# A change to a kernel

A Trainium2 kernel in raw Bass. Each change is traced through the code before it is run; then its result is given, and at the end why.

## The inputs

From the reference program:

~~~python
D_MODEL = 1024
BATCH = 1
SEQ = 512
DEPTH = 1
DEC_BATCH = 8
DEC_SEQ = 4
PAST_LEN = 4096
PAGE_SIZE = 128
HEAD_DIM = 64
NSA_HEADS = 8
NSA_KV_GROUPS = 2
NSA_REP = NSA_HEADS // NSA_KV_GROUPS
NSA_N_BRANCH = 3
CMP_BLOCK = 32
CMP_STRIDE = 16
CMP_SPAN = CMP_BLOCK // CMP_STRIDE
CMP_HIDDEN = 128
SEL_BLOCK = 64
N_SEL = 16
NSA_WINDOW = 512
BLOCKS_PER_PAGE = PAGE_SIZE // SEL_BLOCK
DIL_CONFIGS = ((128, 1), (512, 4), (2048, 16))
N_DIL_GROUPS = 3
DIL_HEADS = 8
SGU_CHUNK = 128
SGU_GROUPS = 8
SGU_WIDTH = SGU_GROUPS * HEAD_DIM
D_FF = 4 * D_MODEL
N_BRANCHES = 3
NSA_Q_W = NSA_HEADS * HEAD_DIM
NSA_KV_W = NSA_KV_GROUPS * HEAD_DIM
DIL_W = DIL_HEADS * HEAD_DIM
COL_SPLITS = (NSA_Q_W, 2 * NSA_N_BRANCH * NSA_KV_W, NSA_N_BRANCH * NSA_HEADS, 3 * N_DIL_GROUPS * DIL_W, 2 * SGU_WIDTH, N_BRANCHES * D_MODEL)
D_IN = sum(COL_SPLITS)
SPLIT_POINTS = tuple(int(c) for c in np.cumsum(COL_SPLITS)[:-1])
BLOCK_Q = 128
SEL_Q_BLOCK = 32
FORCED_SCORE = 1e4
RMS_EPS = 1e-6
~~~

The reference program's inputs, by name, type and shape:

~~~text
x_prompt: float32 [1, 512, 1024]
x_sample: float32 [8, 4, 1024]
cache_cmp_kv: float32 [320, 1, 128, 2, 2, 64]
cache_sel_kv: float32 [320, 1, 128, 2, 2, 64]
cache_win_kv: float32 [8, 1, 512, 2, 2, 64]
cache_dil1_kv: float32 [8, 1, 128, 2, 8, 64]
cache_dil2_kv: float32 [8, 1, 512, 2, 8, 64]
cache_dil3_kv: float32 [8, 1, 2048, 2, 8, 64]
page_table: int32 [8, 32]
norm_mix_g: float32 [1, 1024]
w_in: float32 [1, 1024, 10008]
cmp_pe: float32 [1, 2, 32, 64]
cmp_w1: float32 [1, 2, 2048, 128]
cmp_b1: float32 [1, 2, 128]
cmp_w2: float32 [1, 2, 128, 64]
sgu_ln_g: float32 [1, 512]
sgu_ln_b: float32 [1, 512]
sgu_w: float32 [1, 8, 128, 128]
sgu_b: float32 [1, 8, 128]
w_branch_a: float32 [1, 512, 1024]
w_branch_b: float32 [1, 512, 1024]
w_branch_c: float32 [1, 512, 1024]
w_out: float32 [1, 1024, 1024]
norm_mlp_g: float32 [1, 1024]
w_up: float32 [1, 1024, 4096]
w_down: float32 [1, 4096, 1024]
norm_final_g: float32 [1024]
~~~

## The kernel

This version passes the check below. Parts that the changes do not touch are left out, as marked.

~~~python
from contextlib import ExitStack
import numpy as np
import concourse.bass as bass
from concourse import mybir
F32 = mybir.dt.float32
I32 = mybir.dt.int32
ALU = mybir.AluOpType
ACT = mybir.ActivationFunctionType
AX = mybir.AxisListType
P = 128
D = 1024
KD = D // P
SEQ = 512
B = 8
S = 4
NS = B * S
NT = SEQ + NS
HT = NT // 2
# ... lines 19 to 22 left out
DH = 64
G = 2
R = 4
SCALE = DH ** -0.5
# ... lines 27 to 37 left out
GELU_C = 0.7978845608028654
GELU_A = 0.044715
RMS_EPS = 1e-6
LN_EPS = 1e-5
RING = 9
UNIT = KD * P
# ... lines 44 to 47 left out
C_EPS = C_ONE + P
# ... lines 49 to 67 left out
def shape_constants():
# ... lines 69 to 73 left out
    for at, d in ((C_MC, 1), (C_M4, 4), (C_M16, 16)):
# ... lines 75 to 85 left out
    at = np.arange(P)
# ... lines 87 to 108 left out
    r[:, R_SGU:R_SGU + NS] = (b[:, None] == (np.arange(NS) // S)[None, :]) & (
        s[:, None] <= (np.arange(NS) % S)[None, :])
    return c, r
U_V = 0
U_U = U_V + 4
# ... lines 114 to 120 stand in the diff
def weight_stream(w_in, w_a, w_b, w_c, w_out, w_up, w_down):
    w = np.zeros((N_UNITS, P, UNIT), np.float32)
    def cols(m, c):
        return m[:, c].reshape(-1, P, len(c)).transpose(1, 0, 2)
    def unit(u, m, c):
        w[u].reshape(P, KD, P)[:, :, :len(c)] = cols(m, c)
# ... lines 127 to 132 left out
    at = 1304 + 4608
# ... lines 134 to 136 left out
    for i in range(4):
        w[U_V + i] = v[:, 2 * i:2 * i + 2].reshape(P, UNIT)
    for p in range(4):
        for n in range(9):
            unit(U_DIL + 9 * p + n, w_in, 1304 + n * 512 + P * p + np.arange(P))
# ... lines 142 to 157 stand in the diff
        unit(U_UP + j, w_up, P * j + np.arange(P))
    for j in range(8):
        m = cols(w_down, P * j + np.arange(P))
# ... lines 161 to 184 left out
class Chain:
    def __init__(self, eng, sem):
        self.eng, self.sem, self.n, self.base, self.per = eng, sem, 0, 0, 0
    def on(self, eng):
        self.eng = eng
        return self
    def link(self, ins):
        self.n += 1
        ins.then_inc(self.sem, 1)
        self.wait()
    def count(self, ins):
        self.n += 1
        ins.then_inc(self.sem, 1)
    def wait(self):
        at = self.base + self.n
        hold(self.eng, self.sem, at)
    def enter(self, turn, per):
        self.start, self.per, self.base = self.n, per, turn * per
# ... lines 203 to 206 left out
        self.base = 0
MET = [None, 32]
def hold(eng, sem, value):
    if not isinstance(value, int):
        eng.wait_ge(*MET)
    eng.wait_ge(sem, value)
def trunk(nc, t):
    ctx = ExitStack()
    with ctx:
        def sb(name, shape, stack=ctx, dt=F32):
            return stack.enter_context(nc.sbuf_tensor(name, shape, dt))
        def sem(name):
            return ctx.enter_context(nc.semaphore(name))
        banks = [ctx.enter_context(nc.psum_tensor(f"bank{i}", [P, 512], F32)) for i in range(8)]
# ... lines 221 to 223 left out
        hT = sb("hT", [P, KD, NT])
        oaT = sb("oaT", [P, R, NT])
        obT = sb("obT", [P, 4, NT])
        ocT = sb("ocT", [P, 4, NT])
# ... lines 228 to 230 left out
        bgate = sb("bgate", [P, 2, 3])
        ident = con[:, C_ID:C_ID + P]
        ones = con[:, C_ONE:C_ONE + P]
# ... lines 234 to 240 stand in the diff
        def ring_slot(wr, u):
            return wr[:, u % RING, :]
        class Track:
            put = 0
        bulk = [("dil3", b) for b in range(B)] + [("dil2", b) for b in range(B)] \
            + [("dil1", b) for b in range(B)] + [("win", b) for b in range(B)]
        sent = {"n": 0}
        def bulk_copies(eng, n):
            for name, b in bulk[sent["n"]:sent["n"] + n]:
                src, dst = t["cache_" + name], t["new_" + name]
                w, c = src.shape[1], src.shape[2]
                n_el = (w - S) * c
                if sent["n"] and sent["n"] % 2 == 0:
                    eng.wait_ge(sm["bulk_done"], 16 * sent["n"])
# ... lines 255 to 262 left out
        def load_units(sp, wr, u0, n):
            for u in range(u0, u0 + n):
                if u >= RING:
                    sp.wait_ge(sm["w_used"], u - RING + 1)
                sp.dma_start(ring_slot(wr, u), t["w"][u]).then_inc(w_landed[u % RING], 16)
        def unit_landed(eng, u, turn=0, per=0):
# ... lines 269 to 280 left out
        xk = sb("xk", [P, KD * NT], pc)
        xT = xk[:, :].rearrange("p (k q) -> p k q", k=KD)
# ... lines 283 to 286 left out
        p1 = ExitStack()
# ... lines 288 to 339 left out
        def rms_act(act, ch, src, sqb, n, rstd, squares=True):
# ... lines 341 to 798 left out
        def att_dve(dve, ch, turn, base, widths, nsa, masks, gate=None):
# ... lines 800 to 871 left out
        s_xa = sem("chunk_joined")
# ... lines 873 to 1185 left out
        s_dr = sem("dil_tile_copied")
# ... lines 1187 to 1303 left out
        for gg in range(2):
# ... lines 1305 to 1308 left out
        for gg in range(2):
# ... lines 1310 to 1317 left out
        p4 = ExitStack()
# ... lines 1319 to 1325 left out
        imp = sb("imp", [P, NSEG + 1], p4)
        score = [sb(f"score{i}", [P, NB], p4) for i in range(2)]
        part = sb("part", [P, NB], p4)
        best = sb("best", [P, 8], p4)
# ... lines 1330 to 1335 stand in the diff
        LQ = GB * 3 * 136
        lq = [w1f[:, LQ * i:LQ * i + LQ].rearrange("p (j g c) -> p j g c", j=GB, g=3)
# ... lines 1338 to 1343 stand in the diff
        s_w = sem("window_scores_ready")
        s_wr = sem("window_scores_read")
        s_s = sem("sel_scores_ready")
        s_sr = sem("sel_scores_read")
        s_a = sem("cmp_scores_ready")
# ... lines 1349 to 1352 left out
        s_imr = sem("importance_read")
# ... lines 1354 to 1368 left out
        s_dp = sem("dil_probs_ready")
        s_dt = sem("dil_probsT_written")
        s_dc = sem("dil_probsT_read")
# ... lines 1372 to 1375 left out
        def quad_landed(eng, n):
            for who in range(2):
                got = sum(quad_shares(m)[who] for m in range(n % NQ, n + 1, NQ))
                if quad_shares(n)[who]:
                    eng.wait_ge(s_ql[n % NQ][who], 16 * got)
        def quad_read(eng, n):
            name, gg, c = QUADS[n]
            if name == "win_k":
                eng.wait_ge(s_w, gg + 1)
            elif name == "sel":
                eng.wait_ge(s_s, 8 * gg + c + 1)
            elif name == "sel_v":
                eng.wait_ge(s_e, 10 * gg + c + 1)
# ... lines 1389 to 1394 left out
        def load_quad(eng, engine, who, n):
# ... lines 1396 to 1413 left out
            if name == "win_k":
                src = t["win_k"][b].rearrange("j p n -> p j n")
            elif name == "win_v":
                src = t["win_v"][b].rearrange("j p c n -> p j (c n)")
            elif name == "dil_v":
                src = t["dil_v"][b, :, c, :].rearrange("j p n -> p j n")
            elif c == 0:
                src = t["dil_k0"][b].rearrange("j p n -> p j n")
            else:
                src = t["dil_k12"][b, (c - 1) // 2, (c - 1) % 2].rearrange("j p n -> p j n")
# ... lines 1424 to 1518 left out
        def sel_act(act, gg, c):
            act.wait_ge(s_s, 8 * gg + c + 1)
            act.activation(T[gg][:, 512 * c:512 * c + 512], banks[4 + c % 2][:, :],
                           ACT.Copy).then_inc(s_sr, 1)
# ... lines 1523 to 1543 left out
        def sel_exp_act(act, gg):
            act.wait_ge(s_sm, gg + 1)
            act.activation(T[gg][:, 0:T_NEW + S], T[gg][:, 0:T_NEW + S], ACT.Exp, scale=SCALE,
                           bias=mt[:, gg, 1:2], accum_out=dn[:, gg, 1:2])
            act.activation(T[gg][:, T_NEW + S:T_CMP], T[gg][:, T_NEW + S:T_CMP], ACT.Exp, scale=SCALE,
                           bias=mt[:, gg, 2:3], accum_out=dn[:, gg, 2:3]).then_inc(s_se, 1)
# ... lines 1550 to 1572 left out
        def dil_exp_act(act, gg):
            act.wait_ge(s_dm, gg + 1)
            act.activation(TD[gg][:, :], TD[gg][:, :], ACT.Exp, scale=SCALE, bias=md[:, gg:gg + 1],
                           accum_out=dd[:, gg:gg + 1]).then_inc(s_de, 1)
        def dil_probs_dve(dve, ch, gg):
            dve.wait_ge(s_de, gg + 1)
            ch.link(dve.reciprocal(dd[:, gg:gg + 1], dd[:, gg:gg + 1]))
            dve.tensor_scalar(TD[gg][:, :], TD[gg][:, :], dd[:, gg:gg + 1], None,
                              ALU.mult).then_inc(s_dp, 1)
# ... lines 1582 to 1587 left out
        def flip_pe(pe, gg, k):
            at = 10 * gg + k
            if k in (0, 8, 9):
                pe.wait_ge(s_sp, 3 * gg + (1, 2, 3)[(0, 8, 9).index(k)])
# ... lines 1592 to 1598 stand in the diff
                last = pe.transpose(banks[4 + at % 3][0:m, P * i:P * i + P], T[gg][:, c0:c0 + m], ident)
            last.then_inc(s_ft, 1)
        def flip_act(act, gg, k):
            at = 10 * gg + k
            act.wait_ge(s_ft, at + 1)
            if at >= 3:
                act.wait_ge(s_e, at - 2)
            bank, to = banks[4 + at % 3], pT[:, at % 3, :]
            if k < 9:
                act.activation(to, bank[:, :], ACT.Copy).then_inc(s_fc, 1)
                return
            for i, (c0, m) in enumerate(turns_of(k)):
                last = act.activation(to[0:m, P * i:P * i + P], bank[0:m, P * i:P * i + P], ACT.Copy)
            last.then_inc(s_fc, 1)
# ... lines 1613 to 1641 left out
        def spread_pe(pe, gg):
            pe.wait_ge(s_om, gg + 1)
            pe.wait_ge(s_dc, gg + 1)
            pe.matmul(banks[1][:, 0:64], om[:, :], row[:, R_SPR:R_SPR + 64], start=True,
                      stop=True).then_inc(s_os, 1)
        def spread_act(act, gg):
            act.wait_ge(s_os, gg + 1)
            act.activation(oaT[:, :, SEQ + 16 * gg:SEQ + 16 * gg + 16],
                           banks[1][:, 0:64].rearrange("p (r t) -> p r t", r=R),
                           ACT.Copy).then_inc(s_or, 1)
        def dil_flip_pe(pe, gg):
            pe.wait_ge(s_dp, gg + 1)
            pe.wait_ge(s_dsr, 2)
# ... lines 1655 to 1660 stand in the diff
                                    TD[gg][:, P * c:P * c + m], ident)
            last.then_inc(s_dt, 1)
        def dil_flip_act(act, gg):
            act.wait_ge(s_dt, gg + 1)
            if gg:
                act.wait_ge(s_dvv, 10 * gg)
            for n in range(2):
                act.activation(pTD[:, 512 * n:512 * n + 512], banks[n][:, :], ACT.Copy)
            act.activation(pTD[:, 1024:1152], banks[2][:, 0:P], ACT.Copy)
            act.activation(pTD[0:12, 1152:1280], banks[2][0:12, P:2 * P], ACT.Copy).then_inc(s_dc, 1)
        def dil_values_pe(pe, gg, c):
            if c == 0:
                pe.wait_ge(s_dc, gg + 1)
# ... lines 1674 to 1693 left out
        def dil_spread_pe(pe, gg):
            pe.wait_ge(s_dom, gg + 1)
            pe.wait_ge(s_dc, gg + 1)
# ... lines 1697 to 1699 left out
            last.then_inc(s_dos, 1)
        def dil_spread_act(act, gg):
            act.wait_ge(s_dos, gg + 1)
# ... lines 1703 to 1708 stand in the diff
            def _(sp):
                def load_new(gg):
                    for g in range(3):
# ... lines 1712 to 1726 left out
            @block.gpsimd
            def _(pool):
                for n in range(len(QUADS)):
# ... lines 1730 to 1761 stand in the diff
                ch.count(dve.memset(imp[:, :], 0.0))
                ch.link(dve.memset(qb[:, :, :], 0.0))
                for g in range(G):
# ... lines 1765 to 1801 left out
            def _(pe):
                pe.wait_ge(s_qb, 1)
                cmp_pe(pe)
# ... lines 1805 to 1813 stand in the diff
                    flip_pe(pe, gg, 0)
                    flip_pe(pe, gg, 1)
                    if gg:
                        spread_pe(pe, 0)
                        dil_spread_pe(pe, 0)
                    dil_flip_pe(pe, gg)
# ... lines 1820 to 1827 stand in the diff
        pc.close()
        FACTORS = {1: ("A11", "B11"), 2: ("A12", "B21"), 3: ("S4", "B22"), 4: ("A22", "T4"),
                   5: ("S1", "T1"), 6: ("S2", "T2"), 7: ("S3", "T3")}
        ORDER = (1, 2, 6, 7, 4, 5, 3)
        SEVEN = {2: 1, 6: 2, 7: 3, 4: 4, 5: 6, 3: 7}
        ELEVEN = {2: 2, 6: 3, 7: 4, 4: 8, 5: 10, 3: 11}
        p6 = ExitStack()
        x6 = sb("x6", [P, KD, NT], p6)
        wr7 = sb("wring7", [P, 6, UNIT], p6)
        ws = sb("wsum", [P, 2, 3, 512], p6)
        u7 = sb("u7", [P, 5, HT], p6)
        th = sb("th", [P, 3, 4 * HT], p6)
        acc = sb("acc", [P, NT], p6)
        sqt = sb("sqt", [P, 2, NT], p6)
# ... lines 1842 to 1877 stand in the diff
            if units == 2:
# ... lines 1879 to 1900 stand in the diff
             "T4": cols_of(tm[:, 2, :], 4)}
        def input_sum(dve, b, n):
            out, x, y = {"T1": ("T1", "T3", "B11"), "T2": ("T2", "B22", "T1"),
                         "T3": ("T3", "B22", "T3"), "T4": ("T4", "B21", "T2")}[n]
            return dve.tensor_tensor(b[out], b[x], b[y], ALU.subtract)
        def weight_sum(dve, w, n):
            out, x, y, op = (("S1", "S3", "A22", ALU.add), ("S2", "S1", "A11", ALU.subtract),
                             ("S3", "A11", "S3", ALU.subtract), ("S4", "A12", "S2", ALU.subtract))[n]
            return dve.tensor_tensor(w[out], w[x], w[y], op)
        def product(pe, bank, w, b, k_tiles, first, last):
            for k in range(k_tiles):
                mm = pe.matmul(bank, w[:, P * k:P * k + P], b[:, k, :], start=first and k == 0,
                               stop=last and k == k_tiles - 1)
            return mm
        def made6(eng, at, n):
            if n == 3:
                eng.wait_ge(s_bu, at + 1)
            else:
                eng.wait_ge(s_bm, 6 * at + ORDER.index(n) + 1)
        def sum_of_squares_pe(pe, hf, bank, added, ready, done):
            c = slice(HT * hf, HT * hf + HT)
            pe.wait_ge(*added)
            pe.wait_ge(*ready)
            for m, q in enumerate((acc[:, c], sqt[:, 0, c], sqt[:, 1, c])):
                mm = pe.matmul(bank, ones, q, start=m == 0, stop=m == 2)
            mm.then_inc(done, 1)
        def residual_dve(dve, x, p, p1, scale, s_done, base, made, kept, s_last):
            u2, u3 = u7[:, 0, :], u7[:, 1, :]
            def add(out, a):
                if scale == 1.0:
                    ins = dve.tensor_tensor(out, a, out, ALU.add)
                else:
                    ins = dve.scalar_tensor_tensor(out=out, in0=a, scalar=scale, in1=out,
                                                   op0=ALU.mult, op1=ALU.add)
                ins.then_inc(s_done, 1)
            def read(n):
                dve.wait_ge(s_done, base + n)
# ... lines 1938 to 1949 left out
            dve.tensor_tensor(u2, p[6], p1, ALU.add).then_inc(s_done, 1)
            made(7)
            read(3)
            dve.tensor_tensor(u3, p[7], u2, ALU.add).then_inc(s_done, 1)
# ... lines 1954 to 1977 left out
        def squares_act(act, jp, st):
            for k in (2 * jp, 2 * jp + 1):
                if k >= 3:
                    act.wait_ge(s_xa, 5 * st + k - 2)
                act.activation(acc[:, :] if k == 0 else sqt[:, k % 2, :], x6[:, k, :],
                               ACT.Square).then_inc(s_xs, 1)
        def squares_dve(dve, jp, st):
            for k in (2 * jp, 2 * jp + 1):
                dve.wait_ge(s_xs, 6 * st + k + 1)
                if k:
                    if k > 1:
                        dve.wait_ge(s_xa, 5 * st + k - 1)
                    dve.tensor_tensor(acc[:, :], acc[:, :], sqt[:, k % 2, :], ALU.add
                                      ).then_inc(s_xa, 1)
        def tiles_of_x(jp):
            return [[x6[:, 2 * jp + a, HT * b:HT * b + HT] for b in range(2)] for a in range(2)]
# ... lines 1994 to 2158 stand in the diff
        s_rd = sem("up_product_read")
        s_at = sem("activation_tile_ready")
        flat_h = hT[:, :, :].rearrange("p k q -> p (k q)")
# ... lines 2162 to 2169 left out
        TB = {}
        for g in range(4):
            for name in ("B11", "T3", "B21", "B22"):
                TB[g, name] = cols_of(homes.pop(0), 4)
        for g in range(3):
            for name in ("T1", "T2", "T4"):
# ... lines 2176 to 2182 stand in the diff
            return {"A11": a11, "A12": a12, "S3": a21, "A22": a22, "S1": s[:, 0, :], "S2": s[:, 1, :],
                    "S4": s[:, 2, :]}
        def pair_landed(eng, v):
            for x in range(U7 + 2 * v, U7 + 2 * v + 2):
# ... lines 2187 to 2202 left out
        with nc.Block() as block:
            @block.sync
            def _(sp):
# ... lines 2206 to 2209 left out
                for hf in range(2):
                    for m in range(2 if hf == 0 else 4):
                        n = 4 if hf == 0 else 2
                        sp.wait_ge(sm["h_ready"], 3 * KD + KD * hf + n * m + n)
# ... lines 2214 to 2217 left out
            def _(act):
                def root(n, hf, bank):
                    act.wait_ge(sm["ss_ready"], 2 * n + hf)
                    act.activation(rstd[:, HT * hf:HT * hf + HT], bank[:, 0:HT], ACT.Sqrt,
                                   scale=1.0 / D, bias=con[:, C_EPS:C_EPS + 1]
# ... lines 2223 to 2225 left out
                for n, at in enumerate(FIRST):
                    act.wait_ge(s_pr, n + 1) if n < 3 else act.wait_ge(s_u7, 1)
                    act.activation(u7[:, at, :], first_bank(at), ACT.Relu).then_inc(s_ar, 1)
# ... lines 2229 to 2244 left out
            def _(dve):
# ... lines 2246 to 2268 left out
                def tile_sums(i):
                    b = {n: TB[i // 4, n][:, i % 4, :]
                         for n in ("B11", "T3", "B21", "B22", "T1", "T2", "T4")}
                    for n in ("T1", "T2", "T3", "T4"):
                        ins = input_sum(dve, b, n)
# ... lines 2274 to 2339 left out
                for jp in range(4):
# ... lines 2341 to 2347 left out
                    def made(n):
                        if n == 3:
                            dve.wait_ge(s_u7, 16 + 4 * jp + 4)
                        else:
                            dve.wait_ge(s_dp, DP + 6 * jp + ORDER.index(n) + 1)
# ... lines 2353 to 2358 left out
            def _(pe):
                pair_landed(pe, 0)
                for hf in range(2):
                    for k in range(KD):
                        pe.wait_ge(sm["h_ready"], KD + KD * hf + k + 1)
                        for u in range(2):
                            mm = pe.matmul(first_bank(2 * u + hf), wr7[:, (U7 + u) % 6, P * k:P * k + P],
# ... lines 2366 to 2369 left out
                for i in range(1, 16):
                    w = weight_tiles(i)
                    pair_landed(pe, i)
                    for o, n in enumerate(ORDER):
# ... lines 2374 to 2382 left out
                        if n in (6, 7, 3):
                            pe.wait_ge(s_wt, WT + 4 * (i - 1) + {6: 2, 7: 3, 3: 4}[n])
# ... lines 2385 to 2389 left out
                for jp in range(4):
                    for g in range(4):
# ... lines 2392 to 2394 left out
                        for o, n in enumerate(ORDER):
                            if g == 0:
                                if o == 1:
                                    pe.wait_ge(s_ar, kept(15 + jp))
                                elif o == 0 and jp < 2:
                                    pe.wait_ge(s_rd, up_read(14 + jp, 7))
                                elif o == 0:
                                    pe.wait_ge(s_dr, DR + 11 * (jp - 2) + 11)
                                elif jp == 0:
                                    pe.wait_ge(s_rd, up_read(15, SEVEN[ORDER[o - 1]]))
                                else:
                                    pe.wait_ge(s_dr, DR + 11 * (jp - 1) + ELEVEN[ORDER[o - 1]])
                            if jp == 0 and o == 0:
                                pe.wait_ge(s_at, at_sums(4 * g + 3))
                            if n in (6, 7, 3):
                                pe.wait_ge(s_wt, WT + 4 * (v - 1) + {6: 2, 7: 3, 3: 4}[n])
                            a, b = FACTORS[n]
                            mm = product(pe, prod_bank7(16 + jp, n), w[a], TB[g, b], 4, g == 0,
                                         g == 3)
                            if o == 6:
                                mm.then_inc(s_u7, 1)
                            elif g == 3:
                                mm.then_inc(s_dp, 1)
                            if v == 31 and n in (5, 3):
                                hf = 0 if n == 5 else 1
# ... lines 2420 to 2426 left out
                sp.wait_ge(sm["out_done"], 48 + 16 * 6)
                sp.wait_ge(sm["store_done"], 256)
                sp.wait_ge(sm["bulk_done"], 16 * sent["n"])
# ... lines 2430 to 2436 stand in the diff
       ("w1", (P, 2, 16, HID)), ("w2", (HID, 2, DH)), ("pe_t", (P, 2, 16)), ("b1", (HID, 2)),
       ("page_table", (1, B * PAGES)), ("cmp_pages", (320, P, 256)), ("sel_pages", (320, P, 256)),
       ("win_k", (B, P, 512)), ("win_v", (B, P, 4, P)), ("dil_k0", (B, P, 512)),
       ("dil_k12", (B, 4, 2, P, 512)), ("dil_v", (B, P, 9, 512)),
# ... lines 2441 to 2443 left out
def kernel(x_prompt, x_sample, cache_cmp_kv, cache_sel_kv, cache_win_kv, cache_dil1_kv,
# ... lines 2445 to 2452 left out
    a = {
# ... lines 2454 to 2462 left out
        "bs": np.concatenate([f(sgu_b)[0], np.tile(f(sgu_b)[0, :, :S], (1, B))], 1
# ... lines 2464 to 2479 left out
    for name, shape in _IN:
# ... lines 2481 to 2483 left out
        t[name] = nc.dram_tensor(f"in_{name}", shape, mybir.dt.from_np(v.dtype),
                                 kind="ExternalInput").ap()
# ... lines 2486 to 2508 left out
~~~

## The check

Each version is built for the chip and then run in the instruction-level simulator with its race detector on. The run must end, and the outputs must be finite and agree with the reference within bounds. A version can fail by a data race, a semaphore race, a deadlock, NaN or inf, wrong values, a read of memory that it has not written, or a refusal by the build. The simulator fills memory that was never written with NaN and refuses most reads of bytes that still belong to an earlier tile.

## Change 1, to the kernel above

~~~diff
--- before.py
+++ after.py
@@ -114,7 +114,8 @@
 U_A = U_U + 4
 U_DIL = U_A + 11
 U_MIX = U_DIL + 36
-U_OUT = U_MIX + 36
+U_BR = U_MIX + 24
+U_OUT = U_BR + 12
 U_UP = U_OUT + 8
 U_DN = U_UP + 32
 N_UNITS = U_DN + 32
@@ -142,16 +143,11 @@
     at = 1304 + 4608 + 1024
     rows = np.concatenate([g * 256 + r * DH + d for r in range(R) for g in range(G)])
     br = [w_a[rows], w_b, w_c]
-    u = U_MIX
-    for f in range(13):
-        if f < 12:
-            for h in range(2):
-                unit(u + h, w_in, at + f % 3 * D + P * (2 * (f // 3) + h) + np.arange(P))
-            u += 2
-        if f:
-            w[u] = np.concatenate([cols(br[(f - 1) % 3], P * (2 * ((f - 1) // 3) + h) + np.arange(P))
-                                   for h in range(2)], 1).reshape(P, UNIT)
-            u += 1
+    for f in range(12):
+        two = [P * (2 * (f // 3) + h) + np.arange(P) for h in range(2)]
+        for h in range(2):
+            unit(U_MIX + 2 * f + h, w_in, at + f % 3 * D + two[h])
+        w[U_BR + f] = np.concatenate([cols(br[f % 3], c) for c in two], 1).reshape(P, UNIT)
     for j in range(8):
         w[U_OUT + j] = cols(w_out, P * j + np.arange(P))[:, [0, 2, 4, 6, 1, 3, 5, 7]].reshape(P, UNIT)
     for j in range(32):
@@ -234,7 +230,7 @@
         names = ("const_landed g_landed sq_ready ss_ready std_ready h_ready w_used "
                  "dve_chain act_chain bulk_done out_done store_done".split())
         sm = {n: sem(n) for n in names}
-        x_landed = [sem(f"x_landed{k}") for k in range(KD)]
+        x_landed = [sem(f"input_landed{k}") for k in range(KD)]
         w_landed = [sem(f"w_landed{i}") for i in range(RING)]
         MET[0] = sm["const_landed"]
         dve_chain = Chain(None, sm["dve_chain"])
@@ -1330,6 +1326,7 @@
         mt = sb("mt", [P, 2, 3], p4)
         dn = sb("dn", [P, 2, 3], p4)
         md = sb("md", [P, 2], p4)
+        gst = sb("gst", [P, 2, NT], p4)
         dd = sb("dd", [P, 2], p4)
         om = sb("om", [P, P], p4)
         w1f = w1[:, :, :, :].rearrange("p k j h -> p (k j h)")
@@ -1338,6 +1335,11 @@
               for i in range(2)]
         omD = w1f[:, 2 * LQ:2 * LQ + 512]
         dvn = con[0:3 * S, C_HEAD:C_HEAD + GB * 512].rearrange("p (j n) -> p j n", j=GB)
+        gw = [xk[:, UNIT * i:UNIT * i + UNIT] for i in range(2)]
+        s_gw = [x_landed[4], x_landed[5]]
+        s_gh = sem("gate_half_ready")
+        s_gr = sem("gate_half_read")
+        s_gs = sem("gate_tile_stored")
         s_ql = [[sem(f"quad_landed{i}"), sem(f"quad_landed_pool{i}")] for i in range(NQ)]
         s_vn = sem("new_values_landed")
         s_qb = sem("queries_ready")
@@ -1592,7 +1594,7 @@
             if at >= 3:
                 pe.wait_ge(s_fc, at - 2)
             elif at == 2:
-                pe.wait_ge(s_imr, 2)
+                pe.wait_ge(s_gr, GATES_K)
             else:
                 pe.wait_ge(s_sr, 16)
             for i, (c0, m) in enumerate(turns_of(k)):
@@ -1655,6 +1657,7 @@
             if gg:
                 pe.wait_ge(s_or, gg)
                 pe.wait_ge(s_dor, gg)
+                pe.wait_ge(s_gr, BEFORE_V[9])
             for c in range(10):
                 m = P if c < 9 else 12
                 last = pe.transpose(banks[c // 4][0:m, P * (c % 4):P * (c % 4) + P],
@@ -1703,6 +1706,52 @@
             act.activation(obT[:, :, SEQ + 16 * gg:SEQ + 16 * gg + 16],
                            banks[2][:, 0:64].rearrange("p (k t) -> p k t", k=4),
                            ACT.Copy).then_inc(s_dor, 1)
+        GATES_K, GATES_V = 24, 24
+        BEFORE_K = [GATES_K * i // 17 for i in range(18)]
+        BEFORE_V = [GATES_K + GATES_V * i // 18 for i in range(19)]
+        def gate_halves(gg, c, keys):
+            if keys:
+                at = c - 1 if gg == 0 else 8 + c
+                n = list(range(BEFORE_K[at], BEFORE_K[at + 1])) if at >= 0 else []
+            else:
+                n = list(range(BEFORE_V[9 * gg + c], BEFORE_V[9 * gg + c + 1])) if c < 9 else []
+            return n[1:], n[:1]
+        def gate_bank(h):
+            return banks[6 if h < GATES_K else 0][:, 0:HT]
+        def gate_load(act, u):
+            if u < 2:
+                act.wait_ge(s_a, 1)
+            else:
+                act.wait_ge(s_gh, 2 * u - 2)
+            act.dma_start(gw[u % 2], t["w"][U_MIX + u]).then_inc(s_gw[u % 2], 16)
+        def gate_pe(pe, halves):
+            for h in halves:
+                u, hf = h // 2, h % 2
+                if hf == 0:
+                    pe.wait_ge(s_gw[u % 2], 16 + 16 * (u // 2 + 1))
+                if h == 0:
+                    pe.wait_ge(s_imr, 2)
+                elif h == GATES_K:
+                    pe.wait_ge(s_dc, 1)
+                else:
+                    pe.wait_ge(s_gr, h)
+                for k in range(KD):
+                    mm = pe.matmul(gate_bank(h), gw[u % 2][:, P * k:P * k + P],
+                                   hT[:, k, HT * hf:HT * hf + HT], start=(k == 0), stop=(k == KD - 1))
+                mm.then_inc(s_gh, 1)
+        def gate_act(act, halves):
+            for h in halves:
+                u, hf = h // 2, h % 2
+                if hf == 0 and u >= 2:
+                    act.wait_ge(s_gs, 16 * (u - 1))
+                act.wait_ge(s_gh, h + 1)
+                act.activation(gst[:, u % 2, HT * hf:HT * hf + HT], gate_bank(h), ACT.Tanh, scale=0.5
+                               ).then_inc(s_gr, 1)
+                if hf:
+                    if u + 2 < 24:
+                        gate_load(act, u + 2)
+                    act.wait_ge(s_gr, h + 1)
+                    act.dma_start(t["scr_gates"][u], gst[:, u % 2, :]).then_inc(s_gs, 16)
         with nc.Block() as block:
             SECOND = QAT["sel_v", 1, 0]
             @block.sync
@@ -1730,32 +1779,37 @@
                     load_quad(pool, mybir.EngineType.Pool, 1, n)
             @block.scalar
             def _(act):
+                gate_load(act, 0)
+                gate_load(act, 1)
                 cmp_exp_act(act)
-                for c in range(8):
-                    sel_act(act, 0, c)
-                sel_exp_act(act, 0)
-                sel_act(act, 1, 0)
-                dil_exp_act(act, 0)
-                for c in range(1, 8):
-                    sel_act(act, 1, c)
-                for k in range(2):
-                    flip_act(act, 0, k)
-                dil_flip_act(act, 0)
-                for k in range(2, 10):
-                    flip_act(act, 0, k)
-                    if k == 3:
-                        sel_exp_act(act, 1)
-                    if k == 4:
-                        dil_exp_act(act, 1)
-                for k in range(2):
-                    flip_act(act, 1, k)
-                spread_act(act, 0)
-                dil_spread_act(act, 0)
-                dil_flip_act(act, 1)
-                for k in range(2, 10):
-                    flip_act(act, 1, k)
+                for gg in range(2):
+                    for c in range(9):
+                        mid, end = gate_halves(gg, c, True)
+                        gate_act(act, mid)
+                        if c < 8:
+                            sel_act(act, gg, c)
+                        gate_act(act, end)
+                        if gg and c == 4:
+                            sel_exp_act(act, 0)
+                            dil_exp_act(act, 0)
+                for gg in range(2):
+                    for k in range(2):
+                        flip_act(act, gg, k)
+                    if gg:
+                        spread_act(act, 0)
+                        dil_spread_act(act, 0)
+                    dil_flip_act(act, gg)
+                    for c in range(10):
+                        if c < 8:
+                            flip_act(act, gg, c + 2)
+                        mid, end = gate_halves(gg, c, False)
+                        gate_act(act, mid + end)
+                        if gg == 0 and c == 4:
+                            sel_exp_act(act, 1)
+                            dil_exp_act(act, 1)
                 spread_act(act, 1)
                 dil_spread_act(act, 1)
+                act.wait_ge(s_gs, 16 * 24)
             @block.vector
             def _(dve):
                 ch = dve_chain.on(dve)
@@ -1805,9 +1859,12 @@
                 for gg in range(2):
                     window_pe(pe, gg)
                     for c in range(9):
+                        mid, end = gate_halves(gg, c, True)
                         dil_step_pe(pe, gg, c)
+                        gate_pe(pe, mid)
                         if c < 8:
                             sel_pe(pe, gg, c)
+                        gate_pe(pe, end)
                         if gg == 0 and c == 0:
                             importance_pe(pe)
                 for gg in range(2):
@@ -1820,8 +1877,10 @@
                     for c in range(10):
                         if c < 8:
                             flip_pe(pe, gg, c + 2)
+                        mid, end = gate_halves(gg, c, False)
                         values_pe(pe, gg, c)
                         dil_values_pe(pe, gg, c)
+                        gate_pe(pe, mid + end)
                 spread_pe(pe, 1)
                 dil_spread_pe(pe, 1)
         p4.close()
@@ -1842,36 +1901,26 @@
         pA = ExitStack()
         mT = sb("mT", [P, KD, NT], pA)
         tm = sb("tm", [P, 3, 4 * HT], pA)
-        tb = sb("tb", [P, 3, 3, 2 * HT], pA)
-        gm = sb("gm", [P, 2, 4, HT], pA)
-        s_x6 = sem("x_again_landed")
+        GM = 4
+        gm = sb("gm", [P, GM, 2, NT], pA)
+        s_x6 = x_landed[6]
         s_bu = sem("merge_pair_used")
         s_bm = sem("merge_product_ready")
         s_bk = sem("merge_first_product_kept")
         s_bs = sem("merge_product_read")
         s_wm = sem("merge_weight_sums_ready")
-        s_tm = sem("merge_input_sums_ready")
-        s_gt = sem("merge_gates_ready")
+        s_gl = [x_landed[i] for i in range(GM)]
+        s_bt = sem("branch_tile_ready")
+        s_br = sem("branch_tile_read")
         s_mt = sem("merged_ready")
         s_xs = sem("x_square_ready")
         s_xa = sem("x_square_added")
         s_xl6 = sem("last_square_ready")
-        SEQ6 = []
-        for f in range(13):
-            SEQ6 += [("g", f)] if f < 12 else []
-            SEQ6 += [("b", f - 1)] if f else []
-        SEQ6 += [("o", f) for f in range(4)]
-        UNIT6 = [0]
-        for kind, f in SEQ6:
-            UNIT6 += [UNIT6[-1] + (1 if kind == "b" else 2)]
-        BASE6 = [0]
-        for kind, f in SEQ6:
-            BASE6 += [BASE6[-1] + (11 if kind == "o" else 7)]
         def stream_landed(eng, x):
             s = x % 6
-            eng.wait_ge(w_landed[s], 16 * (-(-(U_MIX - s) // RING) + x // 6 + 1))
+            eng.wait_ge(w_landed[s], 16 * (-(-U_MIX // RING) - (s >= 1) + x // 6 + 1))
         def load_stream(sp, x):
-            sp.dma_start(wr7[:, x % 6, :], t["w"][U_MIX + x]).then_inc(w_landed[x % 6], 16)
+            sp.dma_start(wr7[:, x % 6, :], t["w"][U_BR + x]).then_inc(w_landed[x % 6], 16)
         def prod_bank(at, n):
             return banks[(ORDER.index(n) - at) % 8][:, 0:HT]
         def parts(x, units, m):
@@ -1879,22 +1928,15 @@
                 a, b = wr7[:, x % 6, :], wr7[:, (x + 1) % 6, :]
                 return a[:, 0:512], a[:, 512:1024], b[:, 0:512], b[:, 512:1024]
             return tuple(wr7[:, x % 6, 256 * i:256 * i + 256] for i in range(4))
-        def weights6(at):
-            kind, f = SEQ6[at]
-            a11, a12, a21, a22 = parts(UNIT6[at], 1 if kind == "b" else 2, at)
-            n = 256 if kind == "b" else 512
-            s = [ws[:, at % 2, i, 0:n] for i in range(3)]
+        def weights6(f):
+            a11, a12, a21, a22 = parts(12 + 2 * f, 2, f)
+            s = [ws[:, f % 2, i, :] for i in range(3)]
             return {"A11": a11, "A12": a12, "S3": a21, "A22": a22, "S1": s[0], "S2": s[1], "S4": s[2]}
         def cols_of(ap, k):
             return ap.rearrange("p (k q) -> p k q", k=k)
         H = {"B11": hT[:, 0:4, 0:HT], "T3": hT[:, 0:4, HT:NT], "B21": hT[:, 4:8, 0:HT],
              "B22": hT[:, 4:8, HT:NT], "T1": cols_of(th[:, 0, :], 4), "T2": cols_of(th[:, 1, :], 4),
              "T4": cols_of(th[:, 2, :], 4)}
-        BR = []
-        for i, src in enumerate((oaT, obT, ocT)):
-            BR += [{"B11": src[:, 0:2, 0:HT], "T3": src[:, 0:2, HT:NT], "B21": src[:, 2:4, 0:HT],
-                    "B22": src[:, 2:4, HT:NT], "T1": cols_of(tb[:, i, 0, :], 2),
-                    "T2": cols_of(tb[:, i, 1, :], 2), "T4": cols_of(tb[:, i, 2, :], 2)}]
         mP = mT[:, :, :].rearrange("p (j two) q -> p j two q", two=2)
         M = {"B11": mP[:, :, 0, 0:HT], "T3": mP[:, :, 0, HT:NT], "B21": mP[:, :, 1, 0:HT],
              "B22": mP[:, :, 1, HT:NT], "T1": cols_of(tm[:, 0, :], 4), "T2": cols_of(tm[:, 1, :], 4),
@@ -1994,165 +2036,137 @@
         with nc.Block() as block:
             @block.sync
             def _(sp):
-                for x in range(6):
+                def load_gates(f):
+                    for h in range(2):
+                        sp.dma_start(gm[:, f % GM, h, :], t["scr_gates"][2 * f + h]
+                                     ).then_inc(s_gl[f % GM], 16)
+                for x in range(3):
                     load_stream(sp, x)
-                for k in range(KD):
-                    sp.dma_start(x6[:, k, :], t["xT"][:, k, :]).then_inc(s_x6, 16)
-                for x in range(6, 50):
-                    sp.wait_ge(s_bu, max(at for at in range(28) if UNIT6[at] <= x - 6) + 1)
+                for f in range(2):
+                    load_gates(f)
+                for x in range(3, 6):
                     load_stream(sp, x)
+                for f in range(2, GM):
+                    load_gates(f)
+                for x in range(6, 26):
+                    sp.wait_ge(s_bu, x - 5 if x < 18 else 12 + (x - 18) // 2 + 1)
+                    load_stream(sp, x)
+                    if x < 14:
+                        sp.wait_ge(s_br, 4 * (x - 5))
+                        load_gates(x - 2)
+                    if x < 14 and x >= 6 + 0:
+                        sp.dma_start(x6[:, x - 6, :], t["xT"][:, x - 6, :]).then_inc(s_x6, 16)
             @block.scalar
             def _(act):
-                for at, (kind, f) in enumerate(SEQ6):
-                    made6(act, at, 1)
-                    if at:
-                        act.wait_ge(s_bs, BASE6[at - 1] + (3 if SEQ6[at - 1][0] == "o" else 2))
-                    act.activation(u7[:, 4, :], prod_bank(at, 1), ACT.Copy).then_inc(s_bk, 1)
-                    if kind == "g":
-                        for q, n in ((0, 1), (2, 4), (3, 5), (1, 7)):
-                            act.wait_ge(s_bs, BASE6[at] + n)
-                            g = gm[:, f % 2, q, :]
-                            act.activation(g, g, ACT.Tanh, scale=0.5).then_inc(s_gt, 1)
-                    elif kind == "o" and f < 3:
-                        act.wait_ge(s_bs, BASE6[at] + 11)
+                for f in range(4):
+                    act.wait_ge(s_bm, 6 * f + 1)
+                    if f:
+                        act.wait_ge(s_bs, 11 * (f - 1) + 3)
+                    act.activation(u7[:, 4, :], prod_bank(f, 1), ACT.Copy).then_inc(s_bk, 1)
+                    if f < 3:
+                        act.wait_ge(s_bs, 11 * f + 11)
                         squares_act(act, f, 0)
             @block.vector
             def _(dve):
                 ch = dve_chain.on(dve)
-                def weight_sum6(at, n):
-                    if at >= 24 + 4:
-                        return
-                    w = weights6(at)
+                def weight_sum6(f, n):
                     if n == 0:
-                        for x in range(UNIT6[at], UNIT6[at + 1]):
+                        for x in range(12 + 2 * f, 14 + 2 * f):
                             stream_landed(dve, x)
-                        if at >= 2:
-                            dve.wait_ge(s_bu, at - 1)
+                        if f >= 2:
+                            dve.wait_ge(s_bu, 12 + f - 1)
                     elif n in (1, 3):
-                        dve.wait_ge(s_wm, 4 * at + (n + 1) // 2)
-                    weight_sum(dve, w, n).then_inc(s_wm, 1)
-                def input_sums(b, at, names=("T1", "T2", "T3", "T4")):
-                    for n in names:
-                        if n in ("T2", "T4"):
-                            dve.wait_ge(s_tm, at + {"T2": 1, "T4": 2}[n])
-                        input_sum(dve, b, n).then_inc(s_tm, 1)
-                input_sums(H, 0, ("T1", "T2"))
-                weight_sum6(0, 0)
-                weight_sum6(0, 1)
-                input_sums(H, 0, ("T3",))
-                weight_sum6(0, 2)
-                input_sums(H, 0, ("T4",))
-                weight_sum6(0, 3)
-                for at, (kind, f) in enumerate(SEQ6):
-                    base = BASE6[at]
-                    p = {n: prod_bank(at, n) for n in ORDER}
-                    u2, u3, c1, c2, p1 = (u7[:, n, :] for n in range(5))
-                    if kind == "o":
-                        for n in range(4):
-                            weight_sum6(at + 1, n)
-                        if f == 0:
-                            dve.wait_ge(s_x6, 16 * KD)
-                        else:
-                            squares_dve(dve, f - 1, 0)
-                        residual_dve(dve, tiles_of_x(f), p, p1, 0.5, s_bs, base,
-                                     lambda n: made6(dve, at, n), (s_bk, at + 1),
-                                     s_xl6 if f == 3 else None)
-                        continue
+                        dve.wait_ge(s_wm, 4 * f + (n + 1) // 2)
+                    weight_sum(dve, weights6(f), n).then_inc(s_wm, 1)
+                for f in range(12):
                     jp, i = f // 3, f % 3
-                    m = [[mT[:, 2 * jp + a, HT * b:HT * b + HT] for b in range(2)] for a in range(2)]
-                    g = [gm[:, f % 2, q, :] for q in range(4)]
-                    def to(q, c):
-                        return g[q] if kind == "g" else c
-                    def gated(q, c, n):
-                        if kind == "g":
-                            return
-                        dve.wait_ge(s_gt, 4 * f + {0: 1, 2: 2, 3: 3, 1: 4}[q])
-                        dve.wait_ge(s_bs, base + n)
-                        out = m[q // 2][q % 2]
-                        ins = dve.scalar_tensor_tensor(out=out if i == 0 else c, in0=g[q], scalar=1.0,
-                                                       in1=c, op0=ALU.add, op1=ALU.mult)
-                        if i == 0:
-                            ch.count(ins)
-                            return
-                        ch.link(ins)
-                        ins = dve.tensor_tensor(out, out, c, ALU.add)
-                        if i == 2:
-                            ins.then_inc(s_mt, 1)
-                        else:
-                            ch.count(ins)
-                    dve.wait_ge(s_bk, at + 1)
-                    made6(dve, at, 2)
-                    dve.tensor_tensor(to(0, c1), p[2], p1, ALU.add).then_inc(s_bs, 1)
-                    weight_sum6(at + 1, 0)
-                    gated(0, c1, 1)
-                    made6(dve, at, 6)
-                    dve.tensor_tensor(u2, p[6], p1, ALU.add).then_inc(s_bs, 1)
-                    weight_sum6(at + 1, 1)
-                    made6(dve, at, 7)
-                    dve.wait_ge(s_bs, base + 2)
-                    dve.tensor_tensor(u3, p[7], u2, ALU.add).then_inc(s_bs, 1)
-                    weight_sum6(at + 1, 2)
-                    made6(dve, at, 4)
-                    dve.wait_ge(s_bs, base + 3)
-                    dve.tensor_tensor(to(2, c2), p[4], u3, ALU.add).then_inc(s_bs, 1)
-                    weight_sum6(at + 1, 3)
-                    gated(2, c2, 4)
-                    made6(dve, at, 5)
-                    dve.tensor_tensor(to(3, c1), p[5], u3, ALU.add).then_inc(s_bs, 1)
-                    dve.tensor_tensor(u2, p[5], u2, ALU.add).then_inc(s_bs, 1)
-                    gated(3, c1, 5)
-                    made6(dve, at, 3)
-                    dve.wait_ge(s_bs, base + 6)
-                    dve.tensor_tensor(to(1, c2), p[3], u2, ALU.add).then_inc(s_bs, 1)
-                    gated(1, c2, 7)
-                    if at < 2:
-                        for n in range(2 * at, min(2 * at + 2, 3)):
-                            input_sums(BR[n], 4 + 4 * n)
-                    if kind == "b" and i == 2:
+                    dve.wait_ge(s_gl[f % GM], 16 + 32 * (f // GM + 1))
+                    for q, (h, b) in enumerate(((0, 0), (1, 0), (0, 1), (1, 1))):
+                        dve.wait_ge(s_bt, 3 * f + q + 1) if q < 3 else dve.wait_ge(s_bu, f + 1)
+                        c = slice(HT * b, HT * b + HT)
+                        g, m = gm[:, f % GM, h, c], mT[:, 2 * jp + h, c]
+                        dve.scalar_tensor_tensor(
+                            out=m if i == 0 else g, in0=g, scalar=1.0,
+                            in1=banks[4 * (f % 2) + q][:, 0:HT], op0=ALU.add,
+                            op1=ALU.mult).then_inc(s_br, 1)
+                        if i:
+                            dve.wait_ge(s_br, 4 * f + q + 1)
+                            ins = dve.tensor_tensor(m, m, g, ALU.add)
+                            if i == 2:
+                                ins.then_inc(s_mt, 1)
+                            else:
+                                ch.count(ins)
+                    if i == 1:
+                        ch.wait()
+                    if i == 2:
                         b = {n: M[n][:, jp, :] for n in M}
-                        for n, name in enumerate(("T1", "T2", "T3", "T4")):
+                        for name in ("T1", "T2", "T3", "T4"):
                             if name != "T3":
                                 dve.wait_ge(s_mt, 8 * jp + {"T1": 4, "T2": 5, "T4": 6}[name])
                             input_sum(dve, b, name).then_inc(s_mt, 1)
+                    if f == 10:
+                        for n in range(4):
+                            weight_sum6(0, n)
+                for f in range(4):
+                    if f < 3:
+                        for n in range(4):
+                            weight_sum6(f + 1, n)
+                    if f == 0:
+                        dve.wait_ge(s_x6, 16 + 16 * KD)
+                    else:
+                        squares_dve(dve, f - 1, 0)
+                    def made(n):
+                        if n == 3:
+                            dve.wait_ge(s_bu, 12 + f + 1)
+                        else:
+                            dve.wait_ge(s_bm, 6 * f + ORDER.index(n) + 1)
+                    residual_dve(dve, tiles_of_x(f), {n: prod_bank(f, n) for n in ORDER}, u7[:, 4, :],
+                                 0.5, s_bs, 11 * f, made, (s_bk, f + 1), s_xl6 if f == 3 else None)
             @block.tensor
             def _(pe):
-                for at, (kind, f) in enumerate(SEQ6):
-                    w = weights6(at)
-                    for x in range(UNIT6[at], UNIT6[at + 1]):
+                for f in range(12):
+                    stream_landed(pe, f)
+                    src = (oaT, obT, ocT)[f % 3]
+                    for q, (h, b) in enumerate(((0, 0), (1, 0), (0, 1), (1, 1))):
+                        if f >= 2:
+                            pe.wait_ge(s_br, 4 * (f - 2) + q + 1)
+                        for k in range(4):
+                            mm = pe.matmul(banks[4 * (f % 2) + q][:, 0:HT],
+                                           wr7[:, f % 6, 512 * h + P * k:512 * h + P * k + P],
+                                           src[:, k, HT * b:HT * b + HT], start=(k == 0), stop=(k == 3))
+                        mm.then_inc(s_bt if q < 3 else s_bu, 1)
+                for f in range(4):
+                    w = weights6(f)
+                    for x in range(12 + 2 * f, 14 + 2 * f):
                         stream_landed(pe, x)
                     for o, n in enumerate(ORDER):
-                        if o == 0 and at > 1:
-                            pe.wait_ge(s_bs, BASE6[at - 1])
-                        elif o == 1 and at:
-                            pe.wait_ge(s_bk, at)
-                        elif o > 1 and at:
-                            last = ELEVEN if SEQ6[at - 1][0] == "o" else SEVEN
-                            pe.wait_ge(s_bs, BASE6[at - 1] + last[ORDER[o - 1]])
+                        if f == 0:
+                            if n in (1, 2, 6, 7, 4):
+                                pe.wait_ge(s_mt, 24 + {1: 1, 2: 2, 6: 6, 7: 7, 4: 8}[n])
+                        elif o == 0 and f > 1:
+                            pe.wait_ge(s_bs, 11 * (f - 1))
+                        elif o == 1:
+                            pe.wait_ge(s_bk, f)
+                        elif o > 1:
+                            pe.wait_ge(s_bs, 11 * (f - 1) + ELEVEN[ORDER[o - 1]])
                         if n in (6, 7, 3):
-                            pe.wait_ge(s_wm, 4 * at + {6: 2, 7: 3, 3: 4}[n])
-                        if at == 0 and n in (6, 7, 4):
-                            pe.wait_ge(s_tm, {6: 2, 7: 3, 4: 4}[n])
-                        elif kind == "b" and f < 3 and n == 6:
-                            pe.wait_ge(s_tm, 4 + 4 * f + 4)
-                        elif kind == "o" and f == 0 and n in (1, 2, 6, 7, 4):
-                            pe.wait_ge(s_mt, 24 + {1: 1, 2: 2, 6: 6, 7: 7, 4: 8}[n])
+                            pe.wait_ge(s_wm, 4 * f + {6: 2, 7: 3, 3: 4}[n])
                         a, b = FACTORS[n]
-                        rhs = H if kind == "g" else BR[f % 3] if kind == "b" else M
-                        product(pe, prod_bank(at, n), w[a], rhs[b], 2 if kind == "b" else 4, True, True
+                        product(pe, prod_bank(f, n), w[a], M[b], 4, True, True
                                 ).then_inc(s_bu if n == 3 else s_bm, 1)
-                        if at == 27 and n in (5, 3):
+                        if f == 3 and n in (5, 3):
                             hf = 0 if n == 5 else 1
-                            sum_of_squares_pe(pe, hf, banks[5 if hf else 4][:, 0:HT], (s_xa, 5),
+                            sum_of_squares_pe(pe, hf, banks[4 + hf][:, 0:HT], (s_xa, 5),
                                               (s_xl6, hf + 1), sm["ss_ready"])
         pA.close()
         p7 = ExitStack()
         QT = 4 * HT
         a7 = sb("aT", [P, 14, QT], p7)
         rstd = th[:, 0, 0:NT]
-        s_dp, DP = s_bm, 6 * 28
-        s_dr, DR = s_bs, BASE6[28]
-        s_wt, WT = s_wm, 4 * 28
-        s_ar, AR = s_bk, 28
+        s_dp, DP = s_bm, 24
+        s_dr, DR = s_bs, 44
+        s_wt, WT = s_wm, 16
+        s_ar, AR = s_bk, 4
         s_u7 = sem("ffn_pair_used")
         s_th = sem("hidden_sums_ready")
         s_pr = sem("up_product_ready")
@@ -2176,7 +2190,7 @@
                 TB[g, name] = cols_of(homes.pop(0), 4)
         for name in ("T1", "T2", "T4"):
             TB[3, name] = cols_of(late.pop(0), 4)
-        U7 = U_UP - U_MIX
+        U7 = U_UP - U_BR
         def weight_tiles(v):
             a11, a12, a21, a22 = parts(U7 + 2 * v, 2, v)
             s = ws[:, v % 2, :, :]
@@ -2430,7 +2444,7 @@
 _OUTS = [("yT", (P, KD, NT)), ("kvT", (P, 6, SEQ)), ("kvS", (P, 6, NS)), ("dilT", (4, P, 6, SEQ)),
          ("new_win", (B, 512, 256)), ("new_dil1", (B, 128, 1024)), ("new_dil2", (B, 512, 1024)),
          ("new_dil3", (B, 2048, 1024)), ("sgu_v", (NS, 512))]
-_SCRATCH = [("scr_gate", (B, G, S, R, 3)), ("scr_v", (NS, 2, P))]
+_SCRATCH = [("scr_gates", (24, P, NT)), ("scr_gate", (B, G, S, R, 3)), ("scr_v", (NS, 2, P))]
 _IN = [("xT", (P, KD, NT)), ("con", (P, C_END)), ("row", (P, R_END)), ("norm_g", (P, 3, KD)),
        ("w", (N_UNITS, P, UNIT)), ("ln_g", (1, 512)), ("ln_b", (1, 512)), ("wsT", (P, 8, P)),
        ("ws4", (NS, 8, NS)), ("bs", (2, 4, P + NS)), ("half", (2, P)),
~~~

### Trace

1. Hunks in order.
   - Unit numbering: U_BR = U_MIX + 24, U_OUT = U_BR + 12. `weight_stream` now writes 24 mix units, then 12 branch units.
   - `x_landed` semaphores are renamed.
   - p4 gains `gst` [P,2,NT], views `gw` over `xk`, and semaphores `s_gw` (x_landed[4], [5]), `s_gh`, `s_gr`, `s_gs`.
   - `flip_pe` at==2 waits `s_gr` 24. `dil_flip_pe` with gg=1 waits `s_gr` BEFORE_V[9].
   - New helpers: `gate_halves`, `gate_bank`, `gate_load`, `gate_pe`, `gate_act`.
   - The scalar program is reordered with gate work, and the tensor program gets `gate_pe` calls.
   - Phase 6: `gm` becomes [P,4,2,NT], the branches use plain products over eight banks, and only four Strassen steps remain.
   - The phase 7 bases are 24, 44, 16 and 4, with U7 = U_UP - U_BR.
   - `scr_gates` scratch is added.

2. Unit numbering. U_A = 8, U_DIL = 19, U_MIX = 55, U_BR = 79, U_OUT = 91, U_UP = 99, so N_UNITS stays at 163. Mix unit 2f+h holds gate f, half h; `gate_load` reads U_MIX + u and the result is stored to `scr_gates[u]`. `load_gates(f)` reads 2f+h. The indices agree.

3. Landing counts in `stream_landed`. Units 0..54 on RING 9 give slot 0 seven landings and slots 1..5 six each. The new form -(-55//9) - (s>=1) gives 7 and 6, which matches. U7 = 20, and the sp loop loads x up to 25, the first six feed-forward units. At x = 18 the wait is `s_bu` 13, which is the first "o" pair and the reader of x = 12. That is consistent.

4. `gate_load` semaphores. x_landed[4] presumably stands at 16 from the first phase, and `gate_pe` waits 16 + 16*(u//2+1), so u=0 gives 32 and u=2 gives 48. Slot reuse for u=2 waits `s_gh` 2, which means halves 0 and 1 are done. The arithmetic holds if halves are taken in ascending order. Other users of `xk` in this phase are left out.

5. Are the halves issued in ascending order? BEFORE_K[i] = 24*i//17 gives 0, 1, 2, 4, 5, 7, 8, 9, 11, ... for i = 0, 1, 2, ... For gg=0, `at = c - 1`:
   - c=0 gives at=-1 and an empty list.
   - c=1 gives n=[0].
   - c=2 gives n=[1].
   - c=3 gives at=2 and n=[2, 3].
   The return is `return n[1:], n[:1]`, so at c=3 mid=[3] and end=[2]. The tensor program runs `gate_pe(pe, mid)`, then `sel_pe`, then `gate_pe(pe, end)`. Half 3 is therefore issued before half 2.

6. First trips on the tensor queue.
   - c=1: mid=[] and end=[0]. h=0 waits `s_gw[0]` 32 and `s_imr` 2, then `s_gh` becomes 1.
   - c=2: end=[1]. The wait is `s_gr` 1, then `s_gh` becomes 2.
   - The scalar engine answers each half with one `s_gr` increment, so `s_gr` = 2 after both. On h=1 it also loads u=2 and stores tile 0.
   - c=3: mid=[3], so u=1 and hf=1. The landing wait is skipped because hf is not 0. h is neither 0 nor 24, so `pe.wait_ge(s_gr, h)` asks for `s_gr` >= 3.

7. Can anything raise `s_gr` to 3? Its only printed increment is in `gate_act`, after `act.wait_ge(s_gh, h + 1)`. The scalar program at c=3 computes the same mid=[3] and calls `gate_act(act, mid)` before `sel_act(act, 0, 3)`. There it waits for `s_gh` >= 4. `s_gh` stands at 2, and its only printed increment is the last matmul of each half in `gate_pe`. The tensor engine stands at `s_gr` >= 3 and the scalar engine at `s_gh` >= 4. Each needs an increment that the other would give only after its own wait, so neither moves.

8. Could another queue break it? `s_gr` and `s_gh` are created in this change as "gate_half_read" and "gate_half_ready", and the sync, gpsimd and vector hunks gain no increment of either. The engines take their programs in order. A TensorE reorder only pulls weight loads ahead, so half 2's matmuls, queued behind the wait, cannot slip past it. The cycle does not depend on timing.

9. Does the value phase have the same fault? BEFORE_V = 24 + 24*i//18 gives 24, 25, 26, 28. At gg=0, c=2, n=[26, 27] and `mid + end` = [27, 26]. Half 27 waits `s_gr` 27 with only 26 read. The inversion repeats there, though execution never arrives.

10. Bank sharing of the gate halves. Bank 6 carries halves 0..23 from after `s_imr` 2 until the flip at==2, which waits `s_gr` 24. Bank 0 carries the rest after `s_dc` 1, and `dil_flip_pe` for gg=1 waits BEFORE_V[9] = 36. With ascending issue this pairs up; users of bank 0 in left-out lines cannot be judged.

11. Phase 6 gate buffer. For i > 0, `scalar_tensor_tensor` writes g in place and increments `s_br`; then `dve.tensor_tensor(m, m, g, ALU.add)` reads g and signals `s_mt` or the chain. In sp, x=7 waits `s_bu` 2 and `sp.wait_ge(s_br, 8)`, then `load_gates(5)` overwrites gm slot 1. The f=1, q=3 add starts on that same `s_br` 8 and still reads gm slot 1. Nothing printed orders that read before the DMA write, so this is a data race. It is in a later block, behind the stall.

12. Remaining phase 6 waits. Bank reuse at f>=2 waits `s_br` 4(f-2)+q+1, which matches the four reads per step. Products 1, 2, 6, 7 and 4 for f=0 of the last part wait `s_mt` 25, 26, 30, 31 and 32, and the 32, which stands ahead of the first write to step 11's banks, follows the reads of those banks in queue order. `s_x6` waits 16 + 128 for eight loads. DP=24, DR=44, WT=16 and AR=4 match four steps of 6, 11, 4 and 1.

13. Space and operands. `gst` adds 4352 bytes per partition; the total cannot be formed from the printed lines. ScalarE reads PSUM and writes SBUF in `gate_act`, and each matmul is 272 fp32 columns in one bank, which is legal.

14. Weighing. The printed lines show one certain cycle, at gg=0, c=3, where half 3 is placed before half 2 on both engines. The race on gm slot 1 is real but lies behind it. The forecast is a hang in the attention block, with the tensor engine waiting on `s_gr` 3 and the scalar engine on `s_gh` 4.

Verdict before the run: it deadlocks (chance of passing: 3 in 100).

### Result

The version deadlocked.

~~~text
DeadlockException: Deadlock detected!
simulate(): machine quiescent with 50 timeline(s) still parked — deadlock:
  core 0 I-10065: parked on SemWait { wait: SyncWait { sync_type: semaphore, id: 206, ant_name: Some("sel_scores_ready"), wait_mode: sem_ge_imm, wait_value: Some(4), wait_reg: None }, receive_overhead_ns: 8 }
  core 0 I-11967: parked on SemWait { wait: SyncWait { sync_type: semaphore, id: 191, ant_name: Some("gate_half_ready"), wait_mode: sem_ge_imm, wait_value: Some(4), wait_reg: None }, receive_overhead_ns: 8 }
  core 0 I-12368: parked on SemWait { wait: SyncWait { sync_type: semaphore, id: 225, ant_name: Some("dil_scores_ready"), wait_mode: sem_ge_imm, wait_value: Some(9), wait_reg: None }, receive_overhead_ns: 7 }
[cut]
~~~

## Trying a fix

Steps 5 to 7 found this: the parked wait for "gate_half_ready" at 4 is ScalarE taking half 3 before half 2; "sel_scores_ready" at 4 is starved behind it. Halves must ascend. Step 11's race and the ambiguous `s_gs` count are mended too.

~~~diff
--- before.py
+++ after.py
@@ -1716,5 +1716,5 @@
             else:
                 n = list(range(BEFORE_V[9 * gg + c], BEFORE_V[9 * gg + c + 1])) if c < 9 else []
-            return n[1:], n[:1]
+            return n[:-1], n[-1:]
         def gate_bank(h):
             return banks[6 if h < GATES_K else 0][:, 0:HT]
@@ -1744,5 +1744,5 @@
                 u, hf = h // 2, h % 2
                 if hf == 0 and u >= 2:
-                    act.wait_ge(s_gs, 16 * (u - 1))
+                    act.wait_ge(s_gs, 16 * u)
                 act.wait_ge(s_gh, h + 1)
                 act.activation(gst[:, u % 2, HT * hf:HT * hf + HT], gate_bank(h), ACT.Tanh, scale=0.5
@@ -2053,5 +2053,5 @@
                     load_stream(sp, x)
                     if x < 14:
-                        sp.wait_ge(s_br, 4 * (x - 5))
+                        sp.wait_ge(s_br, 4 * (x - 5) + 1)
                         load_gates(x - 2)
                     if x < 14 and x >= 6 + 0:
~~~

Each pair now splits in ascending order on both engines, and `mid + end` ascends too. Waiting for `16 * u` counts every store already issued, so store u-1 cannot stand in for store u-2. The extra `s_br` count follows the slot's last add and needs only gates already loaded. No space is added. Left-out DVE waits around the moved exponentials and left-out users of `xk` or the banks remain the risk. Chance of passing: 72 in 100.

The patched version passed the check.

The run confirms that ascending halves cure the wait cycle; the patched version was not run on a chip. The `s_gs` and `s_br` hunks were never run alone, so no run shows that either is needed; the reasons for them come from the code alone. Waiting for `16 * u` is more order than the `gst` slot needs: it gives up the overlap of tile u's first Tanh with store u-1. A store semaphore per slot would keep it.

## Why change 1 failed

The deciding rule comes from the code: two in-order programs must not each wait for an increment that the other gives only later. Before the change no half-by-half handshake stood in this block; the gate products ran in the later merge block, where both programs followed `SEQ6`. A chip would hang as well: the Trainium skill's page "Debugging Trainium Hangs" names unsatisfiable semaphore waits as a cause.

The trace in hindsight. The forecast was right, and steps 5 to 8 decide it. Step 11's race on `gm` lay behind the stall, so no run showed it; the patched version's `4 * (x - 5) + 1` waits for a multiply that VectorE issues only after the slot's last add has completed, by `ch.wait()` at `i == 1` or by the `s_mt` waits at `i == 2`. The trace never tested `act.wait_ge(s_gs, 16 * (u - 1))`: at u=2 the value 16 can be filled by parts of stores 0 and 1, both possibly in flight, and store 1's increments are ordered neither after the wait nor after store 0's. The patched version waits for both stores there. Steps 4 and 10 left users of `xk` and bank 0 open, and the passing run raised no objection to them.

To carry over. When interleaved work is split into sublists that two engines hand back and forth by running counts, write out the first sublist with two elements and check that both engines issue its elements in ascending count.
